# Rework of the S5 mixer's injection stage and of the batch pipeline around it: complex combination moved to TensorE, half-batch hand-offs, reordered output, lag and GLU-weight work

A Trainium2 kernel in raw Bass, reviewed for correctness before it was run.

## The reference

~~~python
import math
import jax, jax.numpy as jnp
from jax import lax
import numpy as np
D_MODEL = 1024
BATCH = 1
SEQ = 512
DEPTH = 2
CHUNK = 64
N_META = 16
SSM_GROUP = 16
SSM_GROUPS = D_MODEL // SSM_GROUP
SSM_STATE = 64
SSM_DT_MIN = 1e-3
SSM_DT_MAX = 1e-1
N_HEADS = 16
N_KV_HEADS = 4
HEAD_DIM = 64
Q_PER_KV = N_HEADS // N_KV_HEADS
WINDOW = 128
WINDOW_CHUNKS = WINDOW // CHUNK
QKV_DIM = (N_HEADS + 2 * N_KV_HEADS) * HEAD_DIM
D_FF = -(-8 * D_MODEL // (3 * 256)) * 256
RMS_EPS = 1e-5
NEG_INF = -1e30
kernel_name = "interleaved_s5_swa_sink_hybrid"
def rms_norm(x, g):
    xf = x.astype(jnp.float32)
    y = xf * lax.rsqrt(jnp.mean(xf * xf, axis=-1, keepdims=True) + RMS_EPS)
    return y.astype(x.dtype) * g
def swiglu_ffn(h, w_gate, w_up, w_down):
    return (jax.nn.silu(h @ w_gate) * (h @ w_up)) @ w_down
def _linear_recurrence_combine(left, right):
    a_l, b_l = left
    a_r, b_r = right
    return (a_l * a_r, a_r * b_l + b_r)
def s5_mixer(h, lam_re, lam_im, log_dt, b_re, b_im, c_re, c_im, d_skip, w_glu_a, w_glu_b):
    bsz, length, _ = h.shape
    u = h.astype(jnp.float32).reshape(bsz, length, SSM_GROUPS, SSM_GROUP)
    lam = lax.complex(jnp.minimum(lam_re.astype(jnp.float32), -1e-4),
                      lam_im.astype(jnp.float32))
    dt = jnp.exp(log_dt.astype(jnp.float32))[:, None]
    lam_bar = jnp.exp(lam * dt)
    b_mat = lax.complex(b_re.astype(jnp.float32), b_im.astype(jnp.float32))
    b_bar = ((lam_bar - 1.0) / lam)[..., None] * b_mat
    c_mat = lax.complex(c_re.astype(jnp.float32), c_im.astype(jnp.float32))
    bu = jnp.einsum('blgp,gnp->blgn', u, b_bar)
    a_seq = jnp.broadcast_to(lam_bar[None, None], (1, length, SSM_GROUPS, SSM_STATE))
    _, states = lax.associative_scan(_linear_recurrence_combine, (a_seq, bu), axis=1)
    y = jnp.real(jnp.einsum('blgn,gpn->blgp', states, c_mat))
    y = y + d_skip.astype(jnp.float32).reshape(SSM_GROUPS, SSM_GROUP) * u
    g = jax.nn.gelu(y.reshape(bsz, length, D_MODEL)).astype(h.dtype)
    return (g @ w_glu_a) * jax.nn.sigmoid(g @ w_glu_b)
def _shift_chunks(t, j):
    if j == 0:
        return t
    pad = [(0, 0)] * t.ndim
    pad[1] = (j, 0)
    return jnp.pad(t, pad)[:, :t.shape[1]]
def sink_window_attention(h, w_qkv, b_qkv, sinks, w_o, b_o):
    bsz, length, _ = h.shape
    seq = length - N_META
    n_chunks = seq // CHUNK
    qkv = h @ w_qkv + b_qkv
    q = qkv[..., :N_HEADS * HEAD_DIM].reshape(bsz, length, N_KV_HEADS, Q_PER_KV, HEAD_DIM)
    k = qkv[..., N_HEADS * HEAD_DIM:(N_HEADS + N_KV_HEADS) * HEAD_DIM].reshape(
        bsz, length, N_KV_HEADS, HEAD_DIM)
    v = qkv[..., (N_HEADS + N_KV_HEADS) * HEAD_DIM:].reshape(bsz, length, N_KV_HEADS, HEAD_DIM)
    scale = 1.0 / math.sqrt(HEAD_DIM)
    sink = sinks.astype(jnp.float32).reshape(N_KV_HEADS, Q_PER_KV)
    q_m, k_m, v_m = q[:, :N_META], k[:, :N_META], v[:, :N_META]
    s_mm = jnp.einsum('bqkgd,bmkd->bkgqm', q_m, k_m).astype(jnp.float32) * scale
    sink_mm = jnp.broadcast_to(sink[None, :, :, None, None], s_mm.shape[:-1] + (1,))
    p_mm = jax.nn.softmax(jnp.concatenate([s_mm, sink_mm], axis=-1), axis=-1)[..., :-1]
    out_m = jnp.einsum('bkgqm,bmkd->bqkgd', p_mm.astype(v.dtype), v_m)
    out_m = out_m.reshape(bsz, N_META, N_HEADS * HEAD_DIM)
    q_r = q[:, N_META:].reshape(bsz, n_chunks, CHUNK, N_KV_HEADS, Q_PER_KV, HEAD_DIM)
    k_r = k[:, N_META:].reshape(bsz, n_chunks, CHUNK, N_KV_HEADS, HEAD_DIM)
    v_r = v[:, N_META:].reshape(bsz, n_chunks, CHUNK, N_KV_HEADS, HEAD_DIM)
    shifts = list(range(WINDOW_CHUNKS - 1, -1, -1))
    k_band = jnp.concatenate([_shift_chunks(k_r, j) for j in shifts], axis=2)
    v_band = jnp.concatenate([_shift_chunks(v_r, j) for j in shifts], axis=2)
    band_shift = jnp.repeat(jnp.array(shifts, dtype=jnp.int32), CHUNK)
    band_valid = (jnp.arange(n_chunks, dtype=jnp.int32)[:, None] - band_shift[None, :]) >= 0
    s_meta = jnp.einsum('bcqkgd,bmkd->bckgqm', q_r, k_m).astype(jnp.float32) * scale
    s_band = jnp.einsum('bcqkgd,bcskd->bckgqs', q_r, k_band).astype(jnp.float32) * scale
    s_band = jnp.where(band_valid[None, :, None, None, None, :], s_band, NEG_INF)
    sink_r = jnp.broadcast_to(sink[None, None, :, :, None, None], s_meta.shape[:-1] + (1,))
    p = jax.nn.softmax(jnp.concatenate([s_meta, s_band, sink_r], axis=-1), axis=-1)
    p_meta = p[..., :N_META].astype(v.dtype)
    p_band = p[..., N_META:-1].astype(v.dtype)
    out_r = (jnp.einsum('bckgqm,bmkd->bcqkgd', p_meta, v_m)
             + jnp.einsum('bckgqs,bcskd->bcqkgd', p_band, v_band))
    out_r = out_r.reshape(bsz, seq, N_HEADS * HEAD_DIM)
    out = jnp.concatenate([out_m, out_r], axis=1)
    return out @ w_o + b_o
def setup_inputs(seed: int = 0) -> dict:
    key = jax.random.key(seed)
    ks = jax.random.split(key, 24)
    n_ssm = (DEPTH + 1) // 2
    n_att = DEPTH // 2
    f32 = jnp.float32
    nrm = lambda k, shape, s: jax.random.normal(k, shape, f32) * s
    n_idx = jnp.arange(SSM_STATE, dtype=f32)
    return {
        "x": nrm(ks[0], (BATCH, SEQ, D_MODEL), 1.0),
        "meta_tokens": nrm(ks[1], (N_META, D_MODEL), 1.0),
        "ln_mix": 1.0 + nrm(ks[2], (DEPTH, D_MODEL), 0.02),
        "ln_ffn": 1.0 + nrm(ks[3], (DEPTH, D_MODEL), 0.02),
        "ssm_lam_re": -0.5 + nrm(ks[4], (n_ssm, SSM_GROUPS, SSM_STATE), 0.01),
        "ssm_lam_im": math.pi * n_idx[None, None, :] + nrm(ks[5], (n_ssm, SSM_GROUPS, SSM_STATE), 0.01),
        "ssm_log_dt": jax.random.uniform(ks[6], (n_ssm, SSM_GROUPS), f32,
                                         minval=math.log(SSM_DT_MIN), maxval=math.log(SSM_DT_MAX)),
        "ssm_b_re": nrm(ks[7], (n_ssm, SSM_GROUPS, SSM_STATE, SSM_GROUP), (2 * SSM_GROUP) ** -0.5),
        "ssm_b_im": nrm(ks[8], (n_ssm, SSM_GROUPS, SSM_STATE, SSM_GROUP), (2 * SSM_GROUP) ** -0.5),
        "ssm_c_re": nrm(ks[9], (n_ssm, SSM_GROUPS, SSM_GROUP, SSM_STATE), SSM_STATE ** -0.5),
        "ssm_c_im": nrm(ks[10], (n_ssm, SSM_GROUPS, SSM_GROUP, SSM_STATE), SSM_STATE ** -0.5),
        "ssm_d": nrm(ks[11], (n_ssm, D_MODEL), 1.0),
        "ssm_w_glu_a": nrm(ks[12], (n_ssm, D_MODEL, D_MODEL), D_MODEL ** -0.5),
        "ssm_w_glu_b": nrm(ks[13], (n_ssm, D_MODEL, D_MODEL), D_MODEL ** -0.5),
        "attn_w_qkv": nrm(ks[14], (n_att, D_MODEL, QKV_DIM), D_MODEL ** -0.5),
        "attn_b_qkv": nrm(ks[15], (n_att, QKV_DIM), 0.02),
        "attn_sinks": nrm(ks[16], (n_att, N_HEADS), 0.5),
        "attn_w_o": nrm(ks[17], (n_att, N_HEADS * HEAD_DIM, D_MODEL), (N_HEADS * HEAD_DIM) ** -0.5),
        "attn_b_o": nrm(ks[18], (n_att, D_MODEL), 0.02),
        "ffn_w_gate": nrm(ks[19], (DEPTH, D_MODEL, D_FF), D_MODEL ** -0.5),
        "ffn_w_up": nrm(ks[20], (DEPTH, D_MODEL, D_FF), D_MODEL ** -0.5),
        "ffn_w_down": nrm(ks[21], (DEPTH, D_FF, D_MODEL), D_FF ** -0.5),
        "ln_f": 1.0 + nrm(ks[22], (D_MODEL,), 0.02),
    }
def reference(x, meta_tokens, ln_mix, ln_ffn, ssm_lam_re, ssm_lam_im, ssm_log_dt,
              ssm_b_re, ssm_b_im, ssm_c_re, ssm_c_im, ssm_d, ssm_w_glu_a, ssm_w_glu_b,
              attn_w_qkv, attn_b_qkv, attn_sinks, attn_w_o, attn_b_o,
              ffn_w_gate, ffn_w_up, ffn_w_down, ln_f):
    bsz = x.shape[0]
    meta = jnp.broadcast_to(meta_tokens.astype(x.dtype)[None], (bsz, N_META, D_MODEL))
    h_res = jnp.concatenate([meta, x], axis=1)
    for i in range(DEPTH):
        j = i // 2
        h = rms_norm(h_res, ln_mix[i])
        if i % 2 == 0:
            mix = s5_mixer(h, ssm_lam_re[j], ssm_lam_im[j], ssm_log_dt[j],
                           ssm_b_re[j], ssm_b_im[j], ssm_c_re[j], ssm_c_im[j],
                           ssm_d[j], ssm_w_glu_a[j], ssm_w_glu_b[j])
        else:
            mix = sink_window_attention(h, attn_w_qkv[j], attn_b_qkv[j], attn_sinks[j],
                                        attn_w_o[j], attn_b_o[j])
        h_res = h_res + mix
        h_res = h_res + swiglu_ffn(rms_norm(h_res, ln_ffn[i]),
                                   ffn_w_gate[i], ffn_w_up[i], ffn_w_down[i])
    out = rms_norm(h_res, ln_f)
    return out[:, N_META:]
_drawn_inputs = setup_inputs
def setup_inputs(seed=0):
    import zlib
    import numpy as np
    out = dict(_drawn_inputs(seed))
    spreads = {}
    factors = {'ln_mix': 5.061,
     'ln_ffn': 2.93,
     'ssm_lam_re': 64.0,
     'attn_b_qkv': 2.863,
     'attn_sinks': 64.0,
     'attn_b_o': 19.821,
     'ln_f': 7.964}
    for name, (base, spread) in spreads.items():
        noise = np.random.default_rng([zlib.crc32(name.encode()), seed]).standard_normal(out[name].shape)
        drawn = base * np.exp(spread * noise) if base else spread * noise
        out[name] = __import__('jax').numpy.asarray(drawn.astype(out[name].dtype))
    for name, factor in factors.items():
        out[name] = (out[name] * factor).astype(out[name].dtype)
    return out
~~~

## The kernel before

This version passed the check below.

Parts that the change does not touch are left out, as marked.

~~~python
import math
from contextlib import ExitStack
import concourse.bass as bass
from concourse import mybir
F32 = mybir.dt.float32
F32R = mybir.dt.float32r
ALU = mybir.AluOpType
ACT = mybir.ActivationFunctionType
AX_X = mybir.AxisListType.X
P = 128
D = 1024
KB = D // P
SEQ, META = 512, 16
L = SEQ + META
HALF = L // 2
EPS = 1e-5
GROUPS, GROUP, STATE = 64, 16, 64
T = P // GROUP
C = L // T
CS = C - 1
PAIRS = GROUPS // 2
BATCHES = 8
TA = 8
PB = PAIRS // BATCHES
GB = 2 * PB
LOG2E = 1.0 / math.log(2.0)
ROUND = 1.5 * 2.0 ** 23
TWO_PI_HIGH = 6.28125
TWO_PI_LOW = 2 * math.pi - TWO_PI_HIGH
PI_BELOW = 3.1415925
LAM_NAMES = ("lam_bar_re", "lam_bar_im", "w_re", "w_im", "decay", "turn_re", "turn_im")
HEADS, KV_HEADS, HD = 16, 4, 64
CHUNK = 64
QB = 2 * CHUNK
BLOCKS = SEQ // QB
BAND = 2 * CHUNK
WIN = META + BAND
WINDOWS = SEQ // CHUNK - 1
HALVES = ((0, 0), (0, 1), (1, 0), (1, 1))
ROWS = 32
STEPS = KV_HEADS * BLOCKS
GLU_EARLY = 6
FIRST_QUERIES = 3
QUERY_STEPS = 2 * (KB - FIRST_QUERIES)
WO_STEPS = {QUERY_STEPS + i: (i % 2, 2 * (i // 2)) for i in range(STEPS - QUERY_STEPS)}
WO_EARLY = 2 * (len(WO_STEPS) // 2)
SCALE = 1.0 / math.sqrt(HD)
FF = -(-8 * D // (3 * 256)) * 256
FB = FF // P
DOWN_TILES = ((0, 6), (6, 6), (12, 5), (17, 5))
QUAD_GLU, N_GLU = 0, 4
QUAD_UP = (4, 28)
N_UP = FB // 2
QUAD_DOWN = (QUAD_UP[0] + N_UP, QUAD_UP[1] + N_UP)
N_DOWN = 4
QUAD_KV = QUAD_DOWN[0] + 2 * N_DOWN
QUAD_Q = QUAD_KV + 1
QUAD_WO = QUAD_Q + 2
assert QUAD_WO + 2 == QUAD_UP[1]
VEC = {"ln_ffn0": 0, "ln_mix1": 8, "ln_ffn1": 16, "ln_f": 24, "b_o": 32, "b_qkv": 40}
VECS = 52
STREAM_LINE, STREAM_SHIFT = 512, 256
FIRST = 256
def trunk(nc, x, meta_tokens, ln_mix, ln_ffn, lam_re, lam_im, log_dt, b_re, b_im, c_re, c_im,
          ssm_d, w_glu_a, w_glu_b, w_qkv, b_qkv, sinks, w_o, b_o, w_gate, w_up, w_down, ln_f, out):
    ctx = ExitStack()
    with ctx:
        def sb(name, shape, dt=F32, scope=ctx, align=32):
            return scope.enter_context(nc.sbuf_tensor(name, shape, dt, align_bytes=align))
# ... lines 70 to 72 left out
        def sem(name):
            return ctx.enter_context(nc.semaphore(name))
# ... lines 75 to 91 left out
        banks = ctx.enter_context(nc.psum_tensor("banks", [P, 8, 512], F32))
        y_dram = nc.dram_tensor("y_dram", (BATCHES, T, GROUP, GB, C), F32, kind="Internal").ap()
        k_dram = nc.dram_tensor("k_dram", (BATCHES, PB, 2, GROUP, 2 * T - 1, GROUP), F32, kind="Internal").ap()
# ... lines 95 to 125 left out
        read = sb("read", [P, 3, 2, PB, T + 1, GROUP], scope=s5)
        read_t = sb("read_t", [P, PB, T, GROUP], scope=s5)
        k_lag = sb("k_lag", [P, 2, T, GROUP], scope=s5)
        k_toep = sb("k_toep", [P, 2, GB, P], scope=s5)
        turn = sb("turn", [P, 2, 2, PB, CS], scope=s5)
        turn_t = sb("turn_t", [P, 2, PB, TA, TA], scope=s5)
        decay_row = sb("decay_row", [P, 2, PB, CS], scope=s5)
        rows_only = ExitStack()
        u_row = sb("u_row", [C, 2, 16, T, GROUP], scope=rows_only)
        rows_only.close()
        zt = sb("zt", [P, 2, PB, CS], scope=s5)
        state = sb("state", [P, 2, 2, PB, CS], scope=s5)
        y_act = sb("y_act", [P, 2, GB, C], scope=s5)
        y_feat = sb("y_feat", [P, 2, T, C], scope=s5)
        inj_T = sb("inj_T", [P, PB, 2, P], scope=s5)
        u_state = sb("u_state", [P, GROUPS, C], scope=s5)
        nat = {k: sb("nat_" + k, [P, PAIRS, GROUP], scope=s5) for k in ("b_re", "b_im", "c_re", "neg_c_im")}
        bbar_pair = sb("bbar_pair", [P, 2, PAIRS, 2 * GROUP], scope=s5)
        lam_t = sb("lam_t", [P, len(LAM_NAMES), PAIRS], scope=s5)
        powr = sb("powr", [P, 2, T + 1, PAIRS], scope=s5)
        fine = sb("fine", [P, 2, PAIRS, TA + 1], scope=s5)
        coarse = sb("coarse", [P, 2, PAIRS, TA + 1], scope=s5)
        pow_t = sb("pow_t", [P, 2, 4, PAIRS], scope=s5)
        s5.close()
        after_mixer.close()
# ... lines 151 to 253 left out
        def _(sp):
            def load_tile(quad, tile, src, rows=KB, wait=True):
                if wait:
                    sp.wait_ge(w_split, 4 * quad + 2 * tile - 2)
                sp.dma_start(raw[:, tile, 0:rows, :], src).then_inc(raw_loaded[tile], 16)
            def by_rows(w):
                return w.rearrange("(k p) n -> p k n", p=P)
            def place_lags(b):
# ... lines 262 to 266 left out
                if b >= 2:
                    sp.wait_ge(y_ready, b - 1)
                sp.wait_ge(k_stored, 16 * (b + 1))
                for s in range(T):
                    sp.dma_start(
                        k_toep[(T - 1 - s) * GROUP:(T - s) * GROUP, b % 2],
                        k_dram[b, :, :, :, T - 1 - s:2 * T - 1 - s, :].rearrange("r j q t c -> q (r j) (t c)"),
                    ).then_inc(toep_placed, 16)
            sp.dma_start(row["lam_re"][:], lam_re.rearrange("o (r j) n -> (o r) (j n)", j=2)).then_inc(rows_loaded, 16)
            sp.dma_start(row["lam_im"][:], lam_im.rearrange("o (r j) n -> (o r) (j n)", j=2)).then_inc(rows_loaded, 16)
# ... lines 277 to 290 left out
            for j in range(2):
                sp.dma_start(gain_nat[j * STATE:(j + 1) * STATE], gain_v[:, j].to_broadcast([STATE, PAIRS, GROUP])).then_inc(gain_loaded, 16)
            for j in range(2):
                sp.dma_start(gain_diag[j * GROUP:(j + 1) * GROUP], gain_v[:, j].to_broadcast([GROUP, PAIRS, GROUP])).then_inc(consts_loaded, 16)
                sp.dma_start(d_diag[j * GROUP:(j + 1) * GROUP],
                             ssm_d.rearrange("o (r j q) -> o j r q", j=2, q=GROUP)[:, j].to_broadcast([GROUP, PAIRS, GROUP])).then_inc(consts_loaded, 16)
            sp.dma_start(sink_row[:], sinks[0:1, :].to_broadcast([P, HEADS])).then_inc(consts_loaded, 16)
            for name, v, n in (("ln_ffn0", ln_ffn[0], KB), ("ln_mix1", ln_mix[1], KB), ("ln_ffn1", ln_ffn[1], KB),
                               ("ln_f", ln_f, KB), ("b_o", b_o[0], KB), ("b_qkv", b_qkv[0], 12)):
                sp.dma_start(vecs_row[VEC[name]:VEC[name] + n, :], v.rearrange("(k p) -> k p", p=P)).then_inc(consts_loaded, 16)
            for i in range(N_GLU):
                if i == 1:
                    sp.wait_ge(zeros_made, 1)
                    sp.dma_start(k_dram.rearrange("b r j q t c -> (b r j q) (t c)")[:, 0:(T - 1) * GROUP].rearrange("(p m) n -> p m n", p=P),
                                 k_toep[:, 0, 0:BATCHES, 0:(T - 1) * GROUP]).then_inc(zeros_stored, 16)
                    place_lags(0)
                    for b in range(BATCHES):
                        if b + 1 < BATCHES:
                            place_lags(b + 1)
                load_tile(i, 0, by_rows(w_glu_b[0])[:, :, 2 * P * i:2 * P * (i + 1)], wait=i > 0)
                if i == 1:
                    b = BATCHES - 1
                    sp.wait_ge(y_stored, 16 * BATCHES)
                    sp.wait_ge(gt_split, b - 1)
                    for g in range(GB // 2, GB):
                        sp.dma_start(y_feat[g * GROUP:(g + 1) * GROUP, b % 2],
                                     y_dram[b, :, :, g, :].rearrange("s q c -> q s c")).then_inc(y_placed, 16)
                load_tile(i, 1, by_rows(w_glu_a[0])[:, :, 2 * P * i:2 * P * (i + 1)], wait=i > 0)
            def load_ffn(layer):
                with sp.Fori(0, N_UP, 1) as i:
                    load_tile(QUAD_UP[layer] + i, 0, by_rows(w_gate[layer])[:, :, bass.ds(i * (2 * P), 2 * P)])
                    load_tile(QUAD_UP[layer] + i, 1, by_rows(w_up[layer])[:, :, bass.ds(i * (2 * P), 2 * P)])
                with sp.Fori(0, N_DOWN, 1) as i:
                    for t, (k0, nk) in enumerate(DOWN_TILES):
                        load_tile(QUAD_DOWN[layer] + 2 * i + t // 2, t % 2,
                                  by_rows(w_down[layer])[:, k0:k0 + nk, bass.ds(i * (2 * P), 2 * P)], rows=nk)
            load_ffn(0)
            qkv = by_rows(w_qkv[0])
            load_tile(QUAD_KV, 0, qkv[:, :, HEADS * HD:HEADS * HD + 2 * P])
            load_tile(QUAD_KV, 1, qkv[:, :, HEADS * HD + 2 * P:HEADS * HD + 4 * P])
# ... lines 331 to 346 left out
        def _(pool):
# ... lines 348 to 357 left out
            nc.gpsimd.affine_select(out=ident[:], in_=ident[:], compare_op=ALU.not_equal, fill=1.0, base=0,
                                    pattern=[[-1, P]], channel_multiplier=1).then_inc(consts_made, 1)
            pool.wait_ge(dt_arg, 1)
            nc.gpsimd.tensor_tensor(dt_row[:], two[0:PAIRS, 0:2], dt_log2[:], ALU.pow).then_inc(dt_ready, 1)
# ... lines 362 to 372 left out
            def turns(b):
                pr = slice(b * PB, (b + 1) * PB)
                if b >= 2:
                    pool.wait_ge(state_ready, b - 1)
                if b >= 1:
                    pool.wait_ge(turn_ready, b)
# ... lines 379 to 386 left out
                nc.gpsimd.tensor_tensor(tr, tr, turn_t[:, 0], ALU.subtract)
                nc.gpsimd.tensor_tensor(ti, ti, turn_t[:, 1], ALU.add).then_inc(turn_ready, 1)
            def reads(b):
                pr = slice(b * PB, (b + 1) * PB)
                if b >= 3:
                    pool.wait_ge(y_ready, b - 2)
                rr, ri = read[:, b % 3, 0], read[:, b % 3, 1]
                cr = nat["c_re"][:, pr, :].unsqueeze(2)
# ... lines 395 to 403 left out
                step(nc.gpsimd.tensor_tensor(read_t[:], crb, li, ALU.mult))
                nc.gpsimd.tensor_tensor(ri[:, :, 1:, :], ri[:, :, 1:, :], read_t[:], ALU.subtract).then_inc(read_ready, 1)
            pool.wait_ge(nat_copied, 4)
            nc.gpsimd.memset(k_toep[:, 0], 0.0).then_inc(zeros_made, 1)
# ... lines 408 to 447 left out
        def _(act):
            def round_weights(quad, off, wait=True):
                quad, off = quad + off // 4, off % 4
                slot, j = off // 2, off % 2
                act.wait_ge(raw_loaded[slot], 16 * (quad + 1))
                if wait:
                    act.wait_ge(w_used, 4 * quad + off - 1)
                nc.scalar.copy(w_high[:, j], raw[:, slot, :, j * P:(j + 1) * P]).then_inc(w_rounded, 1)
            act.wait_ge(angle_ready, 1)
            nc.scalar.activation(col["sin"][:], cols_in[:, 3], ACT.Sin)
# ... lines 458 to 486 left out
                    ins.then_inc(u_normed, 1)
                for h in range(2 * i - 2, 2 * i):
                    if i >= 1:
                        act.wait_ge(u_tr, h + 1)
                        b0 = 2 * (h % 2)
                        nc.scalar.copy(u_state[:, 8 * h:8 * h + 8, :].rearrange("p (h g) c -> p h (g c)", h=2),
                                       banks[:, b0:b0 + 2, 0:4 * C]).then_inc(u_copied, 1)
            act.wait_ge(vecs_t, 1)
            nc.scalar.copy(vecs[:], banks[:, 4, 0:VECS]).then_inc(vecs_ready, 1)
            act.wait_ge(vecs_ready, 1)
            nc.scalar.mul(q_bias[:], vecs[:, VEC["b_qkv"]:VEC["b_qkv"] + KB], SCALE)
            def front(b):
                act.wait_ge(inj_tr, b + 1)
                if b >= 1:
                    act.wait_ge(v_ready, b)
                nc.scalar.copy(inj_T[:].rearrange("p r i n -> p (r i n)").rearrange("p (h n) -> p h n", h=2),
                               banks[:, 0:2, :]).then_inc(inj_copied, 1)
            def side(b):
                pr = slice(b * PB, (b + 1) * PB)
                if b == 0:
                    act.wait_ge(coarse_ready, 1)
                    act.wait_ge(rows_cleared, 1)
                if b >= 2:
                    act.wait_ge(state_ready, b - 1)
                nc.scalar.copy(decay_row[:, b % 2, :, 1:], lam_t[:, 4, pr].unsqueeze(2).to_broadcast([P, PB, CS - 1]))
                nc.scalar.copy(turn[:, b % 2, :, :, TA * TA], coarse[:, :, pr, TA]).then_inc(side_ready, 1)
            def read_starts(b):
                pr = slice(b * PB, (b + 1) * PB)
                if b >= 3:
                    act.wait_ge(y_ready, b - 2)
                nc.scalar.copy(read[:, b % 3, 0, :, 0, :], nat["c_re"][:, pr, :])
                nc.scalar.copy(read[:, b % 3, 1, :, 0, :], nat["neg_c_im"][:, pr, :]).then_inc(starts_ready, 1)
            def lags(b):
                act.wait_ge(k_ready, b + 1)
                if b >= 2:
                    act.wait_ge(k_stored, 16 * (b - 1))
                nc.scalar.copy(k_lag[:, b % 2].rearrange("p t c -> p (t c)"), banks[:, 4, 0:P]).then_inc(k_copied, 1)
            def gelu(b):
                act.wait_ge(y_ready, b + 1)
                if b >= 2:
                    act.wait_ge(y_stored, 16 * (b - 1))
                nc.scalar.activation(y_act[:, b % 2].rearrange("p (r j) c -> p j r c", j=2),
                                     banks[:, 6:8, 0:4 * C].rearrange("p j (r c) -> p j r c", r=PB),
                                     ACT.Gelu_apprx_tanh).then_inc(gelu_ready, 1)
            def store_outputs(b):
                act.wait_ge(gelu_ready, b + 1)
                nc.scalar.dma_start(y_dram[b].rearrange("s q g c -> (s q) (g c)"),
                                    y_act[:, b % 2].rearrange("p g c -> p (g c)")).then_inc(y_stored, 16)
            def load_outputs(b):
                act.wait_ge(y_stored, 16 * (b + 1))
                if b >= 2:
                    act.wait_ge(gt_split, b - 1)
                for g in range(GB if b < BATCHES - 1 else GB // 2):
                    nc.scalar.dma_start(y_feat[g * GROUP:(g + 1) * GROUP, b % 2],
                                        y_dram[b, :, :, g, :].rearrange("s q c -> q s c")).then_inc(y_placed, 16)
            def round_input(b):
                act.wait_ge(y_placed, 16 * GB * (b + 1))
                nc.scalar.copy(glu_high[:, b], y_feat[:, b % 2].rearrange("p s c -> p (s c)")).then_inc(gt_rounded, 1)
            read_starts(0)
            read_starts(1)
            front(0)
            lags(0)
            side(0)
            for b in range(BATCHES):
                if b + 2 < BATCHES:
                    read_starts(b + 2)
                if b + 1 < BATCHES:
                    front(b + 1)
                    side(b + 1)
                    if b >= 1:
                        load_outputs(b - 1)
                    lags(b + 1)
                else:
                    load_outputs(b - 1)
                if b >= 1:
                    round_input(b - 1)
                if b == BATCHES - 2:
                    round_weights(QUAD_GLU, 0, wait=False)
                    round_weights(QUAD_GLU, 1, wait=False)
                gelu(b)
                store_outputs(b)
            load_outputs(BATCHES - 1)
            round_input(BATCHES - 1)
            def updated(k, m, n, gain):
                act.wait_ge(added, k + 1)
                act.wait_ge(sq_added, k)
                a, e = (0, L) if n == L else (META, L)
# ... lines 574 to 590 left out
            def spread_norm(index, n):
                act.wait_ge(rstd_spread, index + 1)
                nc.scalar.copy(cols(rstd_row[:], n), rstd_banks(n)).then_inc(rstd_copied, 1)
            def feed_forward(layer, n, it0, adds0, index, gain):
                a, e = (0, L) if n == L else (META, L)
                def up(i, first=False):
                    quad = QUAD_UP[layer] + i
                    for j in range(2):
# ... lines 599 to 603 left out
                    for j in range(2):
                        round_weights(quad, 4 + j)
                        act.wait_ge(up_taken, 2 * i + (2 * it0 + j + 1))
                        nc.scalar.copy(layer_rows(a_high, a1_high, 2 * i + j, n), prod[:, j, a:e]).then_inc(a_rounded, 1)
                def down(i, last):
                    quad = QUAD_DOWN[layer] + 2 * i
# ... lines 610 to 691 left out
        def _(dve):
# ... lines 693 to 705 left out
            TT, TS, STT = nc.vector.tensor_tensor, nc.vector.tensor_scalar, nc.vector.scalar_tensor_tensor
# ... lines 707 to 736 left out
            def natural(i, k, sign):
                dve.wait_ge(nat_tr, i + 1)
                TS(nat[k][:].rearrange("p r q -> p q r"),
                   banks[:, 4 + i % 2, 0:GROUP * PAIRS].rearrange("p (q r) -> p q r", q=GROUP), sign, None, ALU.mult).then_inc(nat_copied, 1)
            natural(0, "b_re", 1.0)
            natural(1, "b_im", 1.0)
# ... lines 743 to 795 left out
            dve.wait_ge(x_squared, T)
            TS(mean_sq[0:C, 0:T], mean_sq[0:C, 0:T], 1.0 / D, EPS, ALU.mult, ALU.add).then_inc(mean_ready0, 1)
            pow_v = pow_t[:].rearrange("p i k r -> p i (k r)").rearrange("p i (r k) -> p i r k", k=4)
            nc.vector.memset(fine[:, 0, :, 0:1], 1.0)
# ... lines 800 to 819 left out
            step(TT(sc, nat["b_im"][:], wi, ALU.mult))
            step(TT(nat["b_re"][:], nat["b_re"][:], sc, ALU.subtract))
            step(TT(nat["b_im"][:], nat["b_im"][:], wr, ALU.mult))
            TT(nat["b_im"][:], nat["b_im"][:], nat_t, ALU.add).then_inc(nat_ready, 1)
            dve.wait_ge(nat_ready, 1)
            def make_injection(b):
                pr = slice(b * PB, (b + 1) * PB)
                both = [P, PB, 2 * T, GROUP]
                powers = power_view()[:, pr]
                b_re = nat["b_re"][:, pr, :].unsqueeze(2)
                b_im = nat["b_im"][:, pr, :].unsqueeze(2)
                if b >= 1:
                    dve.wait_ge(inj_tr, b)
                TT(inj[:].rearrange("p r i t q -> p r (i t) q"), powers.rearrange("p r i t -> p r (i t)").unsqueeze(3).to_broadcast(both),
                   b_re.to_broadcast(both), ALU.mult)
                step(TT(inj_t[:].rearrange("p r i t q -> p r (i t) q"), powers.rearrange("p r i t -> p r (i t)").unsqueeze(3).to_broadcast(both),
                        b_im.to_broadcast(both), ALU.mult))
                re, im = (inj[:, :, i].rearrange("p r t q -> p r (t q)") for i in range(2))
                cross_re, cross_im = (inj_t[:, :, i].rearrange("p r t q -> p r (t q)") for i in range(2))
                TT(re, re, cross_im, ALU.subtract)
                TT(im, im, cross_re, ALU.add).then_inc(inj_ready, 1)
            make_injection(0)
            dve.wait_ge(consts_loaded, 11 * 16)
            dve.wait_ge(consts_made, 1)
            step(TT(diag_mask[:], ident[0:2 * GROUP, 0:GROUP], ident[0:2 * GROUP, GROUP:2 * GROUP], ALU.add))
            step(TT(d_diag[:], d_diag[:], gain_diag[:], ALU.mult))
            TT(d_diag[:], d_diag[:], diag_mask[:].unsqueeze(1).to_broadcast([2 * GROUP, PAIRS, GROUP]), ALU.mult).then_inc(d_ready, 1)
            nc.vector.memset(decay_row[:], 0.0).then_inc(rows_cleared, 1)
            flat = lambda ap: ap.rearrange("p r c -> p (r c)")
            def split_input(b):
                dve.wait_ge(gt_rounded, b + 1)
                TT(glu_low[:, b], y_feat[:, b % 2].rearrange("p s c -> p (s c)"), glu_high[:, b], ALU.subtract).then_inc(gt_split, 1)
            make_injection(1)
            for b in range(BATCHES):
                pr = slice(b * PB, (b + 1) * PB)
                tr, ti = (flat(turn[:, b % 2, i]).unsqueeze(1).to_broadcast([P, 2, PB * CS]) for i in range(2))
                v, cross, out = state_banks(), zt[:].rearrange("p i r c -> p i (r c)"), state[:, b % 2].rearrange("p i r c -> p i (r c)")
                dve.wait_ge(turn_ready, b + 1)
                dve.wait_ge(side_ready, b + 1)
                dve.wait_ge(v_ready, b + 1)
                TT(cross, v, ti, ALU.mult)
                step(TT(v, v, tr, ALU.mult))
                TT(v[:, 0], v[:, 0], cross[:, 1], ALU.add)
                step(TT(v[:, 1], v[:, 1], cross[:, 0], ALU.subtract))
                for i in range(2):
                    ins = nc.vector.tensor_tensor_scan(v[:, i], flat(decay_row[:, b % 2]), v[:, i], 0.0, ALU.mult, ALU.add)
                step(ins)
                TT(cross, v, ti, ALU.mult)
                step(TT(v, v, tr, ALU.mult))
                if b >= 2:
                    dve.wait_ge(y_ready, b - 1)
                TT(out[:, 0], v[:, 0], cross[:, 1], ALU.subtract)
                TT(out[:, 1], v[:, 1], cross[:, 0], ALU.add).then_inc(state_ready, 1)
                if b + 2 < BATCHES:
                    make_injection(b + 2)
                if b >= 2:
                    split_input(b - 2)
                if b == BATCHES - 2:
                    dve.wait_ge(k_ready, BATCHES)
                    split_weights(QUAD_GLU, 0)
                    split_weights(QUAD_GLU, 1)
            split_input(BATCHES - 2)
            split_input(BATCHES - 1)
            step(nc.vector.memset(sq_sum[:], 0.0))
            def updated(k, m, n, gain):
                a, e = (0, L) if n == L else (META, L)
                if gain != "ln_f":
                    dve.wait_ge(x_rounded, k + 1)
                    high, low = (x1_high, x1_low) if gain == "ln_ffn1" else (x_high, x_low)
                    x0, x1 = (0, SEQ) if gain == "ln_ffn1" else (a, e)
                    STT(rows(low, m, x0, x1), rows(residual, m, a, e), gain_of(gain, m), rows(high, m, x0, x1),
                        ALU.mult, ALU.subtract).then_inc(x_split, 1)
                else:
                    dve.wait_ge(added, k + 1)
                    TS(rows(scaled, m, a, e), rows(residual, m, a, e), gain_of(gain, m), None, ALU.mult).then_inc(scaled_ready, 1)
                dve.wait_ge(squared, k + 1)
                TT(sq_sum[:, a:e], sq_sum[:, a:e], square[:, a:e], ALU.add).then_inc(sq_added, 1)
            for i in range(N_GLU):
                quad = QUAD_GLU + i
                for j in range(2):
                    split_weights(quad, 2 + j)
                for j in range(2):
# ... lines 902 to 905 left out
                    res = residual[:, 2 * i + j].rearrange("p (c s) -> p s c", s=T)
                    TT(res, res, prod[:, j].rearrange("p (s c) -> p s c", s=T), ALU.add).then_inc(added, 1)
                    split_weights(quad, 4 + j)
                for j in range(2):
                    updated(2 * i + j, 2 * i + j, L, "ln_ffn0")
            def norm(index, n):
                tt, nt, _ = norm_tiles(n)
                dve.wait_ge(mean_summed, index + 1)
                TS(mean_sq[0:tt, 0:nt], banks[0:tt, 3 if index == 3 else 7, 0:nt], 1.0 / D, EPS, ALU.mult, ALU.add).then_inc(mean_taken, 1)
                if index == 3:
                    return
# ... lines 917 to 921 left out
            def feed_forward(layer, n, it0, adds0, index, gain):
                a, e = (0, L) if n == L else (META, L)
                def up(i, first=False):
                    quad = QUAD_UP[layer] + i
                    for j in range(2):
# ... lines 927 to 933 left out
                    for j in range(2):
# ... lines 935 to 939 left out
                        TT(layer_rows(a_low, a1_low, 2 * i + j, n), prod[:, j, a:e], layer_rows(a_high, a1_high, 2 * i + j, n),
                           ALU.subtract).then_inc(a_split, 1)
                def down(i, last):
                    quad = QUAD_DOWN[layer] + 2 * i
                    for off in range(6):
                        split_weights(quad, 2 + off)
                    for j in range(2):
                        dve.wait_ge(w_used, 4 * quad + (6 + j + 1))
                        r_m = rows(residual, 2 * i + j)
                        TT(tokens_of(r_m, n), tokens_of(r_m, n), bank_view(2 * j, n), ALU.add).then_inc(added, 1)
                        if not last:
                            split_weights(quad, 8 + j)
# ... lines 952 to 993 left out
            def normalize(s):
# ... lines 995 to 1006 left out
                TT(prob_m[:, i, :, 0:META].rearrange("p (h c) k -> p h c k", h=2), prob_e[:, :, :, 0:META],
                   denom[:, i].unsqueeze(3).to_broadcast([P, 2, 2, META]), ALU.mult).then_inc(prob_scaled, 1)
            def out_low(s):
                dve.wait_ge(o_rounded, s + 1)
                TT(heads_out(o_low, s), banks[:, 7, 0:2 * P].rearrange("p (c j q) -> p c j q", c=2, j=2),
                   heads_out(o_high, s), ALU.subtract).then_inc(o_split, 1)
            for i in range(FIRST_QUERIES):
                split_weights(QUAD_Q, 2 + i)
# ... lines 1015 to 1026 left out
            for m in range(KB):
                dve.wait_ge(w_used, 4 * QUAD_WO + m + 1)
                STT(residual[:, m, META:], banks[:, m % 4, 0:SEQ], vecs[:, VEC["b_o"] + m:VEC["b_o"] + m + 1],
                    residual[:, m, META:], ALU.add, ALU.add).then_inc(added, 1)
                split_weights(QUAD_WO, 2 + m)
                updated(2 * KB + m, m, SEQ, "ln_ffn1")
# ... lines 1033 to 1036 left out
            for j in range(4):
                dve.wait_ge(out_tr, 4 + j + 1)
                TS(out_row[:, j, D // 2:], banks[:, j, :], rstd[:, j:j + 1], None, ALU.mult).then_inc(out_right, 1)
        @block.tensor
        def _(pe):
            def product(quad, off, first_k, nk, xh, xl, bank, n, start=True, stop=True, each=None, w_k=0, used=True):
                quad, off = quad + off // 4, off % 4
                j = off % 2
# ... lines 1045 to 1057 left out
                if used:
                    ins.then_inc(w_used, 1)
            pe.wait_ge(consts_made, 1)
            pe.wait_ge(rows_ready, 1)
            for i, k in enumerate(("lam_re", "lam_im", "decay_arg", "angle")):
# ... lines 1063 to 1086 left out
            pe.wait_ge(consts_loaded, 11 * 16)
            nc.tensor.transpose(banks[:, 4, 0:VECS], vecs_row[:], ident[0:VECS, 0:VECS]).then_inc(vecs_t, 1)
            for i in range(8):
                pe.wait_ge(u_normed, i // 2 + 1)
                if i < 2:
                    pe.wait_ge(res_copied, T)
                else:
                    pe.wait_ge(u_copied, i - 1)
                for g in range(8):
                    ins = nc.tensor.transpose(banks[:, 2 * (i % 2) + g // 4, (g % 4) * C:(g % 4 + 1) * C],
                                              u_row[:, i // 2 % 2, 8 * (i % 2) + g].rearrange("c s q -> c (s q)"),
                                              ident[0:C, 0:C])
                ins.then_inc(u_tr, 1)
            def injection(b):
                pe.wait_ge(inj_ready, b + 1)
                if b == 0:
                    pe.wait_ge(u_copied, 8)
                if b >= 1:
                    pe.wait_ge(inj_copied, b)
                for r_ in range(PB):
                    for i in range(2):
                        n = 2 * r_ + i
                        ins = nc.tensor.transpose(banks[:, n // 4, (n % 4) * P:(n % 4 + 1) * P],
                                                  inj[:, r_, i].rearrange("p s q -> p (s q)"), ident[:])
                ins.then_inc(inj_tr, 1)
            def additions(b):
                pe.wait_ge(inj_copied, b + 1)
                pe.wait_ge(u_copied, b + 1)
                if b >= 1:
                    pe.wait_ge(state_ready, b)
                for r_ in range(PB):
                    for j in range(2):
                        for i in range(2):
                            ins = nc.tensor.matmul(banks[j * STATE:(j + 1) * STATE, 2 + i, r_ * CS:(r_ + 1) * CS],
                                                   inj_T[:, r_, i, j * STATE:(j + 1) * STATE],
                                                   u_state[:, b * GB + 2 * r_ + j, 0:CS], start=True, stop=True)
                ins.then_inc(v_ready, 1)
            def lags(b):
                pe.wait_ge(read_ready, b + 1)
                if b == 0:
# ... lines 1127 to 1130 left out
                if b >= 1:
                    pe.wait_ge(k_copied, b)
                def lag_rows(r_):
                    return banks[r_ * 2 * GROUP:(r_ + 1) * 2 * GROUP, 4, 0:P]
                for i in range(2):
                    for r_ in range(PB):
                        ins = nc.tensor.matmul(lag_rows(r_), bbar_pair[:, i, b * PB + r_, :],
                                               read[:, b % 3, i, r_, 0:T].rearrange("p t q -> p (t q)"),
                                               start=i == 0, stop=i == 1)
                    if i == 0:
                        for r_ in range(PB):
                            nc.tensor.matmul(lag_rows(r_)[:, 0:GROUP], ident[0:2 * GROUP, 0:2 * GROUP], d_diag[:, b * PB + r_, :],
                                             start=False, stop=False)
                ins.then_inc(k_ready, 1)
            def outputs(b):
                pe.wait_ge(toep_placed, 16 * T * (b + 1))
                pe.wait_ge(state_ready, b + 1)
                if b >= 1:
                    pe.wait_ge(gelu_ready, b)
                for r_ in range(PB):
                    c0 = r_ * C
                    for j in range(2):
                        nc.tensor.matmul(banks[:, 6 + j, c0:c0 + C], k_toep[:, b % 2, 2 * r_ + j, :],
                                         u_state[:, b * GB + 2 * r_ + j, :], start=True, stop=False)
                    for i in range(2):
                        for j in range(2):
                            hs = slice(j * STATE, (j + 1) * STATE)
                            ins = nc.tensor.matmul(banks[:, 6 + j, c0 + 1:c0 + C],
                                                   read[hs, b % 3, i, r_, 1:T + 1].rearrange("p t q -> p (t q)"),
                                                   state[hs, b % 2, i, r_, :], start=False, stop=i == 1)
                ins.then_inc(y_ready, 1)
            def early_glu(off):
                product(QUAD_GLU, off, 0, GLU_EARLY, glu_high, glu_low, 2 * off, L, stop=False, used=False,
                        each=lambda k: pe.wait_ge(gt_split, k + 1))
            injection(0)
            lags(0)
            additions(0)
            for b in range(BATCHES):
                if b + 1 < BATCHES:
                    injection(b + 1)
                    lags(b + 1)
                    additions(b + 1)
                outputs(b)
            early_glu(0)
            pe.wait_ge(state_ready, BATCHES)
            early_glu(1)
            for k in range(GLU_EARLY, KB):
                pe.wait_ge(gt_split, k + 1)
                for off in range(2):
                    product(QUAD_GLU, off, 0, 1, glu_high, glu_low, 2 * off, L, start=False, stop=k == KB - 1,
                            w_k=k, used=k == KB - 1)
            for i in range(N_GLU):
                for off in range(4):
                    if i > 0:
                        pe.wait_ge(gate_ready if off < 2 else up_taken, 2 * i + (off % 2 - 1))
                    elif off < 2:
                        continue
                    elif off == 3:
                        pe.wait_ge(gelu_ready, BATCHES)
                    product(QUAD_GLU + i, off, 0, KB, glu_high, glu_low, 2 * off, L)
            def mean(index, n):
# ... lines 1192 to 1204 left out
            def first_quad(quad, index, n, bank_free, up_free, x=(x_high, x_low)):
                for off in range(4):
# ... lines 1207 to 1212 left out
                    product(quad, off, 0, KB, *x, 2 * off, n,
                            each=(lambda k: pe.wait_ge(x_split, KB * index + k + 1)) if off == 0 else None)
                    if off == 0:
                        mean(index, n)
# ... lines 1217 to 1243 left out
            first_quad(QUAD_KV, 1, L, [(added, 2 * KB - 1), (added, 2 * KB)], None)
            def query_block(i, half=None):
                if half != 1:
                    if i < 2:
# ... lines 1248 to 1351 left out
_INS = ["x", "meta_tokens", "ln_mix", "ln_ffn", "ssm_lam_re", "ssm_lam_im", "ssm_log_dt", "ssm_b_re", "ssm_b_im",
        "ssm_c_re", "ssm_c_im", "ssm_d", "ssm_w_glu_a", "ssm_w_glu_b", "attn_w_qkv", "attn_b_qkv", "attn_sinks",
        "attn_w_o", "attn_b_o", "ffn_w_gate", "ffn_w_up", "ffn_w_down", "ln_f"]
def kernel(**inputs):
# ... lines 1356 to 1361 left out
    for name in _INS:
        a = _np.ascontiguousarray(inputs[name])
        arrays[f"in_{name}"] = a
        args.append(nc.dram_tensor(f"in_{name}", a.shape, _mybir.dt.from_np(a.dtype), kind="ExternalInput").ap())
    args.append(nc.dram_tensor("out", (1, SEQ, D), F32, kind="ExternalOutput").ap())
# ... lines 1367 to 1370 left out
~~~

## The change

The change takes two VectorE passes per batch out of the injection build. It leaves the two real products in `inj` and `inj_t` and lets TensorE combine and transpose them in PSUM, using `ident` and a new negated identity. Injections are handed to ScalarE in halves, one PSUM bank each, and run a batch further ahead, interleaved between the output matmuls. The early GLU weight splits and one input split move past the batch loop, so the last state scan is not delayed.

~~~diff
--- before.py
+++ after.py
@@ -134,8 +134,9 @@
         u_row = sb("u_row", [C, 2, 16, T, GROUP], scope=rows_only)
         rows_only.close()
         zt = sb("zt", [P, 2, PB, CS], scope=s5)
         state = sb("state", [P, 2, 2, PB, CS], scope=s5)
+        neg_ident = sb("neg_ident", [P, P], scope=s5)
         y_act = sb("y_act", [P, 2, GB, C], scope=s5)
         y_feat = sb("y_feat", [P, 2, T, C], scope=s5)
         inj_T = sb("inj_T", [P, PB, 2, P], scope=s5)
         u_state = sb("u_state", [P, GROUPS, C], scope=s5)
@@ -306,16 +307,16 @@
                     place_lags(0)
                     for b in range(BATCHES):
                         if b + 1 < BATCHES:
                             place_lags(b + 1)
-                load_tile(i, 0, by_rows(w_glu_b[0])[:, :, 2 * P * i:2 * P * (i + 1)], wait=i > 0)
                 if i == 1:
                     b = BATCHES - 1
                     sp.wait_ge(y_stored, 16 * BATCHES)
                     sp.wait_ge(gt_split, b - 1)
                     for g in range(GB // 2, GB):
                         sp.dma_start(y_feat[g * GROUP:(g + 1) * GROUP, b % 2],
                                      y_dram[b, :, :, g, :].rearrange("s q c -> q s c")).then_inc(y_placed, 16)
+                load_tile(i, 0, by_rows(w_glu_b[0])[:, :, 2 * P * i:2 * P * (i + 1)], wait=i > 0)
                 load_tile(i, 1, by_rows(w_glu_a[0])[:, :, 2 * P * i:2 * P * (i + 1)], wait=i > 0)
             def load_ffn(layer):
                 with sp.Fori(0, N_UP, 1) as i:
                     load_tile(QUAD_UP[layer] + i, 0, by_rows(w_gate[layer])[:, :, bass.ds(i * (2 * P), 2 * P)])
@@ -495,13 +496,14 @@
             nc.scalar.copy(vecs[:], banks[:, 4, 0:VECS]).then_inc(vecs_ready, 1)
             act.wait_ge(vecs_ready, 1)
             nc.scalar.mul(q_bias[:], vecs[:, VEC["b_qkv"]:VEC["b_qkv"] + KB], SCALE)
             def front(b):
-                act.wait_ge(inj_tr, b + 1)
-                if b >= 1:
-                    act.wait_ge(v_ready, b)
-                nc.scalar.copy(inj_T[:].rearrange("p r i n -> p (r i n)").rearrange("p (h n) -> p h n", h=2),
-                               banks[:, 0:2, :]).then_inc(inj_copied, 1)
+                for h in range(2):
+                    act.wait_ge(inj_tr, 2 * b + h + 1)
+                    if b >= 1 and h == 0:
+                        act.wait_ge(v_ready, b)
+                    nc.scalar.copy(inj_T[:, h * PB // 2:(h + 1) * PB // 2].rearrange("p r i n -> p (r i n)"),
+                                   banks[:, h, :]).then_inc(inj_copied, 1)
             def side(b):
                 pr = slice(b * PB, (b + 1) * PB)
                 if b == 0:
                     act.wait_ge(coarse_ready, 1)
@@ -546,19 +548,20 @@
             read_starts(1)
             front(0)
             lags(0)
             side(0)
+            front(1)
+            side(1)
             for b in range(BATCHES):
                 if b + 2 < BATCHES:
                     read_starts(b + 2)
                 if b + 1 < BATCHES:
-                    front(b + 1)
-                    side(b + 1)
-                    if b >= 1:
-                        load_outputs(b - 1)
                     lags(b + 1)
-                else:
+                if b >= 1:
                     load_outputs(b - 1)
+                if b + 2 < BATCHES:
+                    side(b + 2)
+                    front(b + 2)
                 if b >= 1:
                     round_input(b - 1)
                 if b == BATCHES - 2:
                     round_weights(QUAD_GLU, 0, wait=False)
@@ -828,20 +831,17 @@
                 powers = power_view()[:, pr]
                 b_re = nat["b_re"][:, pr, :].unsqueeze(2)
                 b_im = nat["b_im"][:, pr, :].unsqueeze(2)
                 if b >= 1:
-                    dve.wait_ge(inj_tr, b)
+                    dve.wait_ge(inj_tr, 2 * b)
                 TT(inj[:].rearrange("p r i t q -> p r (i t) q"), powers.rearrange("p r i t -> p r (i t)").unsqueeze(3).to_broadcast(both),
                    b_re.to_broadcast(both), ALU.mult)
-                step(TT(inj_t[:].rearrange("p r i t q -> p r (i t) q"), powers.rearrange("p r i t -> p r (i t)").unsqueeze(3).to_broadcast(both),
-                        b_im.to_broadcast(both), ALU.mult))
-                re, im = (inj[:, :, i].rearrange("p r t q -> p r (t q)") for i in range(2))
-                cross_re, cross_im = (inj_t[:, :, i].rearrange("p r t q -> p r (t q)") for i in range(2))
-                TT(re, re, cross_im, ALU.subtract)
-                TT(im, im, cross_re, ALU.add).then_inc(inj_ready, 1)
+                TT(inj_t[:].rearrange("p r i t q -> p r (i t) q"), powers.rearrange("p r i t -> p r (i t)").unsqueeze(3).to_broadcast(both),
+                   b_im.to_broadcast(both), ALU.mult).then_inc(inj_ready, 1)
+            dve.wait_ge(consts_made, 1)
+            TS(neg_ident[:], ident[:], -1.0, None, ALU.mult)
             make_injection(0)
             dve.wait_ge(consts_loaded, 11 * 16)
-            dve.wait_ge(consts_made, 1)
             step(TT(diag_mask[:], ident[0:2 * GROUP, 0:GROUP], ident[0:2 * GROUP, GROUP:2 * GROUP], ALU.add))
             step(TT(d_diag[:], d_diag[:], gain_diag[:], ALU.mult))
             TT(d_diag[:], d_diag[:], diag_mask[:].unsqueeze(1).to_broadcast([2 * GROUP, PAIRS, GROUP]), ALU.mult).then_inc(d_ready, 1)
             nc.vector.memset(decay_row[:], 0.0).then_inc(rows_cleared, 1)
@@ -871,14 +871,14 @@
                 TT(out[:, 0], v[:, 0], cross[:, 1], ALU.subtract)
                 TT(out[:, 1], v[:, 1], cross[:, 0], ALU.add).then_inc(state_ready, 1)
                 if b + 2 < BATCHES:
                     make_injection(b + 2)
-                if b >= 2:
+                if 2 <= b < BATCHES - 1:
                     split_input(b - 2)
-                if b == BATCHES - 2:
-                    dve.wait_ge(k_ready, BATCHES)
-                    split_weights(QUAD_GLU, 0)
-                    split_weights(QUAD_GLU, 1)
+            dve.wait_ge(k_ready, BATCHES)
+            split_weights(QUAD_GLU, 0)
+            split_input(BATCHES - 3)
+            split_weights(QUAD_GLU, 1)
             split_input(BATCHES - 2)
             split_input(BATCHES - 1)
             step(nc.vector.memset(sq_sum[:], 0.0))
             def updated(k, m, n, gain):
@@ -1096,22 +1096,24 @@
                     ins = nc.tensor.transpose(banks[:, 2 * (i % 2) + g // 4, (g % 4) * C:(g % 4 + 1) * C],
                                               u_row[:, i // 2 % 2, 8 * (i % 2) + g].rearrange("c s q -> c (s q)"),
                                               ident[0:C, 0:C])
                 ins.then_inc(u_tr, 1)
-            def injection(b):
+            def injection(b, h):
                 pe.wait_ge(inj_ready, b + 1)
                 if b == 0:
                     pe.wait_ge(u_copied, 8)
                 if b >= 1:
-                    pe.wait_ge(inj_copied, b)
-                for r_ in range(PB):
+                    pe.wait_ge(inj_copied, 2 * b - 1 + h)
+                for r_ in range(h * PB // 2, (h + 1) * PB // 2):
                     for i in range(2):
                         n = 2 * r_ + i
-                        ins = nc.tensor.transpose(banks[:, n // 4, (n % 4) * P:(n % 4 + 1) * P],
-                                                  inj[:, r_, i].rearrange("p s q -> p (s q)"), ident[:])
+                        o = banks[:, n // 4, (n % 4) * P:(n % 4 + 1) * P]
+                        nc.tensor.matmul(o, inj[:, r_, i].rearrange("p t q -> p (t q)"), ident[:], start=True, stop=False)
+                        ins = nc.tensor.matmul(o, inj_t[:, r_, 1 - i].rearrange("p t q -> p (t q)"), (ident if i else neg_ident)[:],
+                                               start=False, stop=True)
                 ins.then_inc(inj_tr, 1)
             def additions(b):
-                pe.wait_ge(inj_copied, b + 1)
+                pe.wait_ge(inj_copied, 2 * b + 2)
                 pe.wait_ge(u_copied, b + 1)
                 if b >= 1:
                     pe.wait_ge(state_ready, b)
                 for r_ in range(PB):
@@ -1141,14 +1143,15 @@
                         for r_ in range(PB):
                             nc.tensor.matmul(lag_rows(r_)[:, 0:GROUP], ident[0:2 * GROUP, 0:2 * GROUP], d_diag[:, b * PB + r_, :],
                                              start=False, stop=False)
                 ins.then_inc(k_ready, 1)
-            def outputs(b):
-                pe.wait_ge(toep_placed, 16 * T * (b + 1))
-                pe.wait_ge(state_ready, b + 1)
-                if b >= 1:
-                    pe.wait_ge(gelu_ready, b)
-                for r_ in range(PB):
+            def outputs(b, pairs):
+                if 0 in pairs:
+                    pe.wait_ge(toep_placed, 16 * T * (b + 1))
+                    pe.wait_ge(state_ready, b + 1)
+                    if b >= 1:
+                        pe.wait_ge(gelu_ready, b)
+                for r_ in pairs:
                     c0 = r_ * C
                     for j in range(2):
                         nc.tensor.matmul(banks[:, 6 + j, c0:c0 + C], k_toep[:, b % 2, 2 * r_ + j, :],
                                          u_state[:, b * GB + 2 * r_ + j, :], start=True, stop=False)
@@ -1157,23 +1160,34 @@
                             hs = slice(j * STATE, (j + 1) * STATE)
                             ins = nc.tensor.matmul(banks[:, 6 + j, c0 + 1:c0 + C],
                                                    read[hs, b % 3, i, r_, 1:T + 1].rearrange("p t q -> p (t q)"),
                                                    state[hs, b % 2, i, r_, :], start=False, stop=i == 1)
-                ins.then_inc(y_ready, 1)
+                if PB - 1 in pairs:
+                    ins.then_inc(y_ready, 1)
             def early_glu(off):
                 product(QUAD_GLU, off, 0, GLU_EARLY, glu_high, glu_low, 2 * off, L, stop=False, used=False,
                         each=lambda k: pe.wait_ge(gt_split, k + 1))
-            injection(0)
-            lags(0)
-            additions(0)
+            for b in range(2):
+                for h in range(2):
+                    injection(b, h)
+                if b == 0:
+                    lags(0)
+                    additions(0)
             for b in range(BATCHES):
                 if b + 1 < BATCHES:
-                    injection(b + 1)
+                    additions(b + 1)
+                if b + 2 < BATCHES:
                     lags(b + 1)
-                    additions(b + 1)
-                outputs(b)
+                outputs(b, (0, 1))
+                if b + 2 < BATCHES:
+                    injection(b + 2, 0)
+                outputs(b, (2,))
+                if b + 2 < BATCHES:
+                    injection(b + 2, 1)
+                outputs(b, (3,))
+                if b + 2 == BATCHES - 1:
+                    lags(BATCHES - 1)
             early_glu(0)
-            pe.wait_ge(state_ready, BATCHES)
             early_glu(1)
             for k in range(GLU_EARLY, KB):
                 pe.wait_ge(gt_split, k + 1)
                 for off in range(2):
~~~

## The check

The check is the build for the chip, then a run in the instruction-level simulator with its race detector on. The run must end, and the outputs must be finite and agree with the reference within bounds. The ways it can end:

A. it passes
B. a data race: two accesses to the same memory (SBUF, PSUM or DRAM) that nothing orders, a PSUM bank conflict among them
C. a semaphore race: a wait that different increments can meet, or an increment or clear that is not ordered with a wait and can change what the wait sees
D. deadlock or hang: instructions wait on each other for ever, whether the build finds the cycle, the simulator stops, or the run times out
E. NaN or inf turns up in an output or on the way
F. wrong values: finite, but they differ from the reference by more than the check allows
G. a read of memory that was never written or still holds another tile's data, or an access out of bounds
H. the build refuses the kernel: no space, an operand or instruction that the hardware rules do not allow, or a check of the builder such as low-precision accumulation
I. the chip stops the program with an error

## The review, before the run

**Placement of `neg_ident` (least trusted).** `u_row` is allocated in `rows_only`, which is closed at once, so the buffers allocated next reuse its bytes.
- `u_row` takes 2·16·8·16·4 = 16384 bytes per partition on partitions 0–65.
- `zt` takes 2080 bytes and `state` 4160, so `neg_ident` covers bytes 6240–6751 of that region.
- One `u_row` group is 512 bytes, so these bytes are groups 12 and 13 of slot 0.
- PE reads them in `u_row[:, i // 2 % 2, 8 * (i % 2) + g]` for i = 1 and i = 5, g = 4 and 5. ScalarE's normalisation, which increments `u_normed`, fills them before that.

The older tenants of this region are safe because their first writes come late. `inj_T` follows `inj_tr`, and `zt` and `state` follow `v_ready`. `y_act` and `y_feat` come later still. All of these descend from `injection(0)`, which holds `pe.wait_ge(u_copied, 8)`.

`neg_ident` is different. VectorE writes it before `make_injection(0)`, after only `nat_ready` (its own increment) and `consts_made` (GpSimd's identity). VectorE's earlier `x_squared` wait precedes `mean_ready0`, and the normalisation into `u_row` should depend on that. No visible wait on `u_tr` or `u_copied` lies between it and `TS(neg_ident[:], ident[:], -1.0, ...)`. PE's `u_copied` wait orders only the later reads of `neg_ident`, not this write.

The Trainium skill's "Trainium Architecture — The Big Picture" says engines synchronise only through semaphores. So the write is unordered with ScalarE's write and PE's read of the same bytes. If ScalarE lands last, `neg_ident` holds activations; if VectorE lands in between, `u_state` is corrupted. The race detector should object either way. Only a wait hidden in the roughly twenty omitted VectorE lines could save it.

**Counts.**
- `inj_tr` and `inj_copied` now rise by 2 per batch.
- `front(b)` waits 2b+1 and 2b+2.
- `make_injection(b)` waits 2b, so both halves of b−1 have been read.
- `injection(b, h)` waits 2b−1+h, the copy of the same bank from b−1.
- `additions(b)` waits 2b+2. All agree.

**Injection arithmetic.** Half 0 covers n = 0..3 in bank 0, half 1 n = 4..7 in bank 1. For i = 0 the sum is `inj[0]` minus `inj_t[1]`; for i = 1 it is `inj[1]` plus `inj_t[0]`. Each start/stop pair closes before the next `start=True` in the bank, so clearing its written-bits harms no open sum.

**Engine order.** `front(b+2)` precedes `gelu(b)` on ScalarE. PE issues `injection(b+2, 0)` and `injection(b+2, 1)` before `outputs(b, (3,))`, and they need only `front(b+1)` and `make_injection(b+2)`. VectorE makes the latter after state b, and `side(b)` was done earlier. No cycle was found.

**Lags.** Batch 0 runs up front, 1–6 in loops b = 0..5, and 7 at the end of b = 5. Batch 7 follows its injections, so `k_ready` = 8 still means `inj` and `inj_t` have been read.

**Loop tail.** `load_outputs(7)` needs `gt_split` ≥ 6, which `split_input(5)` gives. The `split_weights(QUAD_GLU, 0)` before it needs only ScalarE's rounding at b = 6. The moved SP load waits for `w_split` ≥ 2 and closes no loop.

**PSUM reuse.** The dropped `pe.wait_ge(state_ready, BATCHES)` is covered by `outputs(7, (0, 1))`. `additions(7)` waits for `inj_copied` = 16, which frees banks 0 and 1 before `early_glu(0)`.

**`neg_ident` read side.** The following VectorE increment of `inj_ready` covers it, by the same in-order pattern the old code used.

**Space and numerics.** 512 more bytes per partition; total use is not visible. Multiplication by ±1 and one fp32 addition should add little error.

Chances: A 11%, B 78%, C 1%, D 2%, E 1%, F 4%, G 1%, H 2%, I 0%.

Forecast: B

## The result

The version failed with a data race.

~~~text
RaceCondition: Single-core race (core 0)
WRITE(neg_ident) without proper synchronization with prior op READ(u_row) which is PE instruction #146, but this WRITE is only synchronized with PE instructions through #68.
Prior Instruction I-3285 :  PE Matmult out=[dt.float32@banks_set+1536:[[4096, 128], [1, 66]]] in=[dt.float32@ident_set:[[128, 66], [1, 66]], dt.float32@u_row_set+1536:[[4096, 66], [1, 128]]] start_tensor_calc=True stop_tensor_calc=True is_transpose=True tile_size=(128, 128) tile_position=(0, 0) 
Current Instruction I-1960 : DVE TensorScalarPtr wait:S[consts_made]>=1 out=[dt.float32@neg_ident_set:[[128, 128], [1, 128]]] in=[dt.float32@ident_set:[[128, 128], [1, 128]], -1] op0=AluOpType.mult reverse0=False op1=AluOpType.bypass reverse1=False apply_transpose=False is_tensor_scalar_addr=False is_scalar_tensor_tensor=False is_tensor_tensor_scan=False negate_second_output=False 
~~~

## The repair

A later version passed the same check. Against the failing version:

~~~diff
--- before.py
+++ after.py
@@ -129,22 +129,22 @@
         k_toep = sb("k_toep", [P, 2, GB, P], scope=s5)
         turn = sb("turn", [P, 2, 2, PB, CS], scope=s5)
         turn_t = sb("turn_t", [P, 2, PB, TA, TA], scope=s5)
         decay_row = sb("decay_row", [P, 2, PB, CS], scope=s5)
         rows_only = ExitStack()
         u_row = sb("u_row", [C, 2, 16, T, GROUP], scope=rows_only)
         rows_only.close()
         zt = sb("zt", [P, 2, PB, CS], scope=s5)
         state = sb("state", [P, 2, 2, PB, CS], scope=s5)
-        neg_ident = sb("neg_ident", [P, P], scope=s5)
         y_act = sb("y_act", [P, 2, GB, C], scope=s5)
         y_feat = sb("y_feat", [P, 2, T, C], scope=s5)
         inj_T = sb("inj_T", [P, PB, 2, P], scope=s5)
+        neg_ident = sb("neg_ident", [P, P], scope=s5)
         u_state = sb("u_state", [P, GROUPS, C], scope=s5)
         nat = {k: sb("nat_" + k, [P, PAIRS, GROUP], scope=s5) for k in ("b_re", "b_im", "c_re", "neg_c_im")}
         bbar_pair = sb("bbar_pair", [P, 2, PAIRS, 2 * GROUP], scope=s5)
         lam_t = sb("lam_t", [P, len(LAM_NAMES), PAIRS], scope=s5)
         powr = sb("powr", [P, 2, T + 1, PAIRS], scope=s5)
         fine = sb("fine", [P, 2, PAIRS, TA + 1], scope=s5)
         coarse = sb("coarse", [P, 2, PAIRS, TA + 1], scope=s5)
         pow_t = sb("pow_t", [P, 2, 4, PAIRS], scope=s5)
         s5.close()
~~~

## Which parts matter

Each of these was run through the same check:

- only the part of the repair at lines 142 to 142 (from `u_state = sb("u_state", [P, GROUPS, C], scope=s5)`) of the failing version: was refused by the build ("ValueError: Tensor name 'neg_ident' already used (TensorDebugInfo(tensor_name='neg_ident', format='NC', shape=VecI64([128, 128]))) /   line 1382, in kernel: trunk(nc, *args) /   line 142, in trunk: neg_ident = sb("neg_ident", [P, P], scope=s5)")

## Why

**The fault.** The line `neg_ident = sb("neg_ident", [P, P], scope=s5)` places a buffer that is written early in bytes that another buffer is still using. `u_row` is allocated in `rows_only`, and `rows_only.close()` follows at once. The next allocations therefore start again at `u_row`'s first byte, although `u_row` is filled and read later.

**The arithmetic, in bytes per partition from the start of `u_row`:**
- `u_row` takes 2·16·8·16·4 = 16384, so it covers 0–16383.
- `zt` takes 2·4·65·4 = 2080 and `state` takes 4160.
- `neg_ident` takes 512 and so covers 6240–6751.

One group of `u_row` is T·GROUP·4 = 512 bytes, so `neg_ident` lies across groups 12 and 13 of slot 0. The message agrees. The PE input `u_row_set+1536` is element 1536 = 12·128, which is byte 6144. The output `banks_set+1536` is bank 3, column 0. In the transpose loop that means an odd `i` and g = 4. Slot 0 leaves i = 1 or i = 5.

**The missing order.** The write is `TS(neg_ident[:], ident[:], -1.0, None, ALU.mult)`. The wait printed with it is `wait:S[consts_made]>=1`, which says only that `ident` exists. Everything VectorE had waited for up to then reaches PE instruction #68; the conflicting transpose is #146. PE's own `pe.wait_ge(u_copied, 8)` in `injection(0, 0)` delays PE's later instructions, its reads of `neg_ident` among them. It does not hold this VectorE write back.

In the code as printed, the other buffers laid over `u_row` are first written after `v_ready`, `inj_tr` or something later. Those semaphores descend from that `u_copied` wait.

**The repair.** It is one move made of two edits. The declaration is removed after `state` and added after `inj_T`. The bytes before it are now 2080 + 4160 + 4224 + 4224 + 4096 = 18784, so `neg_ident` covers 18784–19295, beyond `u_row`'s end at 16384. `inj_T` is the buffer that straddles that end.

No wait was added. The two buffers no longer share a byte, so this cures the race and does not merely silence the check. `y_act`, `y_feat` and `inj_T` move back by 512 bytes. `u_state` and everything after it keep the addresses they had in the failing version.

The run of the added line alone was refused, because it declared the name twice. It says nothing about the race; it shows only that the two edits belong together.

The rest of the change is untouched by the repair and passed with it: the half-batch injections, the doubled `inj_tr` and `inj_copied` counts, the combination on TensorE, the reordered outputs and the moved weight splits. None of it caused this failure.

**Not settled.** The tool names one pair. Groups 12 and 13 of slot 0 are also read by other transposes and are filled, it seems on ScalarE (those lines are left out), and no run lists those conflicts. Holding the `TS` until `u_copied` reaches 8 should also order the write, at the cost of delay; that is not run.

## On a chip

It could do harm on a chip: nothing holds VectorE's write back from the PE transposes of the same SBUF bytes, so it could spoil part of `u_state`, and a later fill of `u_row` could in turn spoil `neg_ident`. This rests on the code and on the Trainium skill's "Trainium Architecture — The Big Picture", which calls unsynchronised access by two engines to the same memory a real hazard. Nothing shown tells whether the timing on hardware would bring the accesses together.

## The review in hindsight

The review was right, on the cause as well as the letter. The deciding step was to treat `rows_only.close()` as the start of an overlay and to work out offsets: "`neg_ident` covers bytes 6240–6751 of that region", hence "groups 12 and 13 of slot 0". The tool's `u_row_set+1536` is group 12.

The second half of the step was to ask what delays the first write, not the reads. It noted that "PE's `u_copied` wait orders only the later reads of `neg_ident`, not this write", and set `neg_ident` against the older tenants, whose first writes come late.

It kept some doubt for a wait hidden in the omitted VectorE lines. That was fair, and the run showed none that reaches the transpose.

It found the counts, the lag order, the engine order and the loop tail safe. The repaired version, which keeps all of them, passed.

## What to carry to other kernels

When a scope is closed early so that later buffers reuse its bytes, add up the sizes and see which new buffer falls inside the closed one. For each such buffer, find its first write and the semaphore that puts this write after the last use of the old buffer; a wait in front of the new buffer's readers does not do that. A constant prepared early does not belong in an overlay whose other tenants are written late, unless its write waits for the old buffer's last use. Moving its declaration past the shared range can be the whole repair, but the buffers that shift with it need the same check.
